# A change to a kernel

A Trainium2 kernel in raw Bass. Each change is traced through the code before it is run; then its result is given, and at the end why.

## The inputs

From the reference program:

~~~python
D_MODEL = 1024
BATCH = 1
SEQ = 512
DEPTH = 2
GRID_W = 64
CTX_LEN = 256
HEAD_DIM = 64
ROPE_BASE = 10000.0
EPS = 1e-6
NEG_INF = -1e30
ATTN_SCALE = HEAD_DIM ** -0.5
Q_BLOCK = 128
CHUNK = 128
A_GROUPS = 4
A_GROUP_DIM = 128
A_WIDTH = A_GROUPS * A_GROUP_DIM
B_HEADS = 4
B_QK_WIDTH = 2 * B_HEADS * HEAD_DIM
B_V_DIM = 2 * HEAD_DIM
B_V_WIDTH = B_HEADS * B_V_DIM
KV_START = 2 * A_WIDTH + B_QK_WIDTH
EVEN_IN = 2 * A_WIDTH + 2 * B_QK_WIDTH + B_V_WIDTH
EVEN_OUT = A_WIDTH + B_V_WIDTH
C_HEADS = 16
C_KV_HEADS = 4
C_GROUP = C_HEADS // C_KV_HEADS
WINDOW = 128
C_Q_WIDTH = C_HEADS * HEAD_DIM
C_KV_WIDTH = C_KV_HEADS * HEAD_DIM
C_IN = C_Q_WIDTH + 2 * C_KV_WIDTH
FFN_HIDDEN = ((8 * D_MODEL + 3 * 256 - 1) // (3 * 256)) * 256
N_EVEN = (DEPTH + 1) // 2
N_ODD = DEPTH // 2
ALPHA = (2 * DEPTH) ** 0.25
BETA = (8 * DEPTH) ** -0.25
LN_EPS = 1e-6
D_FF = ((math.ceil(8 * D_MODEL / 3) + 255) // 256) * 256
RWKV_HEAD = 64
D_A = 3 * D_MODEL // 4
H_A = D_A // RWKV_HEAD
def setup_inputs(seed=0):
    out = dict(first_inputs(seed))
    for name, value in second_inputs(seed + 1).items():
        if name != "x":
            out[name + "_2"] = value
    return out
def setup_inputs(seed=0):
    import zlib
    import numpy as np
    out = dict(_drawn_inputs(seed))
    spreads = {}
    factors = {'norm1_g': 8.0,
     'norm2_g': 6.718,
     'sgu_b': 3.604,
     'diff_lq1': 200.0,
     'diff_lk1': 4.423,
     'diff_lq2': 4.447,
     'diff_subln_g': 8.0,
     'odd_sink': 8.0,
     'final_g': 2.812,
     'ctx_2': 14.806,
     'ada_b_2': 5.44,
     'ev_w2_2': 8.0,
     'ev_a0_2': 8.0,
     'ev_a2_2': 6.339,
     'ev_k_k_2': 170.932,
     'ev_k_a_2': 6.936,
     'ev_r_k_2': 3.054,
     'ev_lnx_g_2': 200.0,
     'ev_lnx_b_2': 200.0,
     'ev_pool_scale_2': 37.187,
     'od_rpb_2': 64.0}
    for name, (base, spread) in spreads.items():
        noise = np.random.default_rng([zlib.crc32(name.encode()), seed]).standard_normal(out[name].shape)
        drawn = base * np.exp(spread * noise) if base else spread * noise
        out[name] = __import__('jax').numpy.asarray(drawn.astype(out[name].dtype))
    for name, factor in factors.items():
        out[name] = (out[name] * factor).astype(out[name].dtype)
    return out
~~~

## The kernel

This version passes the check below. Parts that the changes do not touch are left out, as marked.

~~~python
import math
from contextlib import ExitStack
import concourse.bass as bass
from concourse import mybir
F32 = mybir.dt.float32
F32R = mybir.dt.float32r
ALU = mybir.AluOpType
ACT = mybir.ActivationFunctionType
AX = mybir.AxisListType
P = 128
D = 1024
KC = D // P
# ... lines 13 to 18 left out
HALF = FC // 2
SIDE = 4
RING = 4
SLOT = HALF * P
EPS = 1e-6
GN_EPS = 64e-5
ALPHA = 4 ** 0.25
# ... lines 26 to 28 left out
NCH = TOK // RC
# ... lines 30 to 32 left out
HUGE = 3.0e38
# ... lines 34 to 43 left out
PAIRCOL = {n: c for c, n in enumerate(["mu0r", "mu0k", "mu0v", "mu1r", "mu1k", "mu1v", "w0_0", "w0_1", "a0_0", "a0_1",
# ... lines 45 to 47 left out
NROWS = 784
# ... lines 49 to 61 left out
    def sem(self, name):
        s = self.k.nc.alloc_semaphore(f"{self.name}_{self.k.stage_no}_{name}", num=self.ids.pop(0))
        self.mine.append(s)
        return s
    def sb(self, name, shape, dtype=F32):
        return self.k.tmp.enter_context(self.k.nc.sbuf_tensor(f"{self.name}_{self.k.stage_no}_{name}", shape, dtype))
# ... lines 68 to 75 left out
class Feed:
    def __init__(self, k, plan, ring, name):
        self.plan, self.at = plan, 0
        self.ring = ring
        self.landed = [k.nc.alloc_semaphore(f"{name}_landed{s}") for s in range(RING)]
# ... lines 81 to 83 left out
        for _, n, pattern in plan:
# ... lines 85 to 88 left out
        _, _, pattern = self.plan[stage]
        slot = pattern[j][0]
        before = self.base[stage][slot] + sum(1 for e in pattern[:j] if e[0] == slot)
        return slot, before, sum(1 for e in pattern if e[0] == slot)
    def issue(self, sp, stage, i, ahead=None, only=None):
        for j, (slot, src, mul, off) in enumerate(self.plan[stage][2]):
# ... lines 95 to 119 left out
    def wait(self, pe, i, j):
        slot, before, per = self.count(self.at, j)
        pe.wait_ge(self.landed[slot], 16 * per * i + 16 * (before + 1))
        return slot
# ... lines 124 to 126 left out
        slot, before, per = self.count(self.at, j)
        eng.wait_ge(self.used[slot], per * i + before + 1)
class Split:
    def __init__(self, k, st, slots, width=KC * P):
        self.k, self.slots = k, slots
        self.high = st.sb("high", [P, slots, width], F32R)
        self.low = st.sb("low", [P, slots, width], F32R)
        self.products, self.high_ready = st.sem("products"), st.sem("high_ready")
    def start(self, pe):
        pe.sem_inc(self.products, self.slots)
    def entry(self, i, j, base):
        return len(self.k.feed.plan[self.k.feed.at][2]) * i + base + j
    def write_high(self, act, i, j, base=0):
        feed = self.k.feed
        slot, before, per = feed.count(feed.at, j)
        w = feed.plan[feed.at][2][j][1].shape[2]
        act.wait_ge(feed.landed[slot], 16 * per * i + 16 * (before + 1))
        act.wait_ge(self.products, self.entry(i, j, base) + 1)
        act.activation(self.high[:, j % self.slots, 0:w], feed.ring[:, slot, 0:w], ACT.Copy).then_inc(self.high_ready, 1)
    def write_low(self, pool, i, j, base=0):
        feed = self.k.feed
        slot, before, per = feed.count(feed.at, j)
        w = feed.plan[feed.at][2][j][1].shape[2]
        pool.wait_ge(self.high_ready, self.entry(i, j, base) + 1)
        pool.tensor_tensor(self.low[:, j % self.slots, 0:w], feed.ring[:, slot, 0:w],
                           self.high[:, j % self.slots, 0:w].bitcast(F32), ALU.subtract).then_inc(feed.used[slot], 1)
    def wait(self, pe, i, j):
        feed = self.k.feed
        slot, before, per = feed.count(feed.at, j)
        pe.wait_ge(feed.used[slot], per * i + before + 1)
        return j % self.slots
    def wait_done(self, eng, i, j, base=0):
        eng.wait_ge(self.products, self.entry(i, j, base) + 1 + self.slots)
    def products_of(self, pe, dst, weights, values, first=True, last=True):
        pairs = ((0, 0), (0, 1), (1, 0))
        for n, (a, b) in enumerate(pairs):
            mm = pe.matmul(dst, weights[a], values[b], start=first and n == 0, stop=last and n == 2)
        return mm
class ModulationProducts:
# ... lines 166 to 168 left out
        self.pick4, self.pick = st.sb("mod_pick4", [P, 4, 2]), st.sb("mod_pick", [P, 2])
# ... lines 170 to 179 left out
    def vector(self, dve):
        dve.memset(self.vec[:, :, :], 0.0).then_inc(self.zeroed, 1)
        dve.wait_ge(self.pick_landed, 16)
        for q in (0, 2):
            dve.tensor_tensor(self.pick4[:, q, :], self.pick4[:, q, :], self.pick4[:, q + 1, :], ALU.add)
        dve.drain()
        dve.tensor_tensor(self.pick[:, :], self.pick4[:, 0, :], self.pick4[:, 2, :], ALU.add).then_inc(self.pick_ready, 1)
# ... lines 187 to 191 left out
class SideModulation:
# ... lines 193 to 195 left out
        self.products = ModulationProducts(k, st, names)
        self.rows = st.sb("side_rows", [P, 512])
        self.rows_copied, self.turned = st.sem("side_rows_copied"), st.sem("side_turned")
        self.bank, self.acc = k.ps[:, 6, 0:2 * 48], k.ps[:, 7, :]
    def accumulate(self, pe, i, group):
        side = self.k.side
        if isinstance(group, int) and group == 0:
            pe.wait_ge(self.products.vec_ready, 1)
        else:
            pe.wait_ge(self.rows_copied, group)
        for j in range(4):
            slot = side.wait(pe, i, j)
# ... lines 208 to 210 left out
    def copy(self, dve, i, group):
# ... lines 212 to 214 left out
        dve.tensor_copy(self.rows[:, :], self.acc).then_inc(self.rows_copied, 1)
    def turn(self, pe, group):
        pe.wait_ge(self.rows_copied, group + 1)
        if isinstance(group, int) and group == 0:
            pe.wait_ge(self.products.pick_ready, 1)
# ... lines 220 to 227 left out
def spans(tokens):
    return [(0, LAT, 0), (LAT, TOK, 1)] if tokens == TOK else [(0, LAT, 0)]
class K:
    pass
def program(nc, io, out):
# ... lines 233 to 236 left out
    with ExitStack() as ctx:
        def sb(name, shape):
            return ctx.enter_context(nc.sbuf_tensor(name, shape, F32))
# ... lines 240 to 243 left out
        k.ones = sb("ones", [P, P])
        k.eps = sb("eps", [P, 2])
        k.ps = ctx.enter_context(nc.psum_tensor("ps", [P, 8, 512], F32))
# ... lines 247 to 305 left out
    def __init__(self, k, split, mo_tokens, qkv=None, lora=False):
        self.k, self.split, self.mo_tokens, self.qkv, self.lora = k, split, mo_tokens, qkv, lora
# ... lines 308 to 333 left out
    k.split = split
    k.hn = (new("hn_high", F32R), new("hn_low", F32R)) if split else new("hn", F32)
# ... lines 336 to 397 left out
def modulation(k, c, cc, bias, layer):
    feed = k.feed
    GROUPS = 12
    with ExitStack() as k.tmp, Stage(k, "modulation") as st:
        products = ModulationProducts(k, st, (c, cc))
        rows = st.sb("rows", [P, 2, 512])
        rows_copied, turned, group_read = st.sem("rows_copied"), st.sem("turned"), st.sem("group_read")
        acc, outs = k.ps[:, 0:2, :], k.ps[:, 2, 0:2 * 48]
        norm = rms_stream(k, st, TOK, "mixer", 0, bank=5, r=3)
        loaded = st.sem("stream_loaded")
        sums = StreamSums(k, st, TOK, 5, loaded, 0, [norm.sq[:, c, :] for c in range(4)])
# ... lines 409 to 423 left out
        def _(pe):
# ... lines 425 to 429 left out
            pe.wait_ge(products.vec_ready, 1)
            for g in range(GROUPS):
                if g >= 2:
                    pe.wait_ge(rows_copied, g - 1)
                for j in range(RING):
                    slot = feed.wait(pe, g, j)
# ... lines 436 to 438 left out
                if g == 1:
                    pe.wait_ge(products.pick_ready, 1)
# ... lines 441 to 444 left out
                elif g == KC + 1:
# ... lines 446 to 448 left out
        def _(dve):
            products.vector(dve)
            for g in range(GROUPS):
                feed.wait_done(dve, g, RING - 1)
                if g >= 2:
# ... lines 454 to 460 stand in the diff
            both = outs.rearrange("p (n s) -> p n s", s=2)
            for s in range(2):
                dve.tensor_tensor(k.mod[:, :, s], both[:, :, s], col(k, bias, layer * 48, 48), ALU.add)
    feed.at += 1
def pad_bias(k, sp, zeros):
    sp.dma_start(k.padded.rearrange("(p r) c -> p r c", p=120),
                 zeros[0:120, 0:PADW].unsqueeze(1).to_broadcast([120, 2, PADW])).then_inc(k.bias_sem, 16)
# ... lines 468 to 480 left out
        mm = pe.matmul(k.ps[32 * i:32 * i + 32, bank, 0:q], k.ones[:, 0:32], values[:, q * i:q * (i + 1)], start=first, stop=last)
    return mm
class StreamSums:
    def __init__(self, k, st, tokens, bank, updated, base, squares=None):
        self.k, self.tokens, self.bank, self.updated, self.base, self.sq = k, tokens, bank, updated, base, squares
# ... lines 486 to 491 left out
    def tensor(self, pe, c):
        if self.sq:
            pe.wait_ge(self.squared, c + 1)
            values = self.sq[c % len(self.sq)]
        else:
            pe.wait_ge(self.updated, self.base + c + 1)
            values = self.k.h[:, c, 0:self.tokens]
        quarter_sums(self.k, pe, self.bank, values, self.tokens // 4, c == 0, c == KC - 1).then_inc(self.summed, 1)
# ... lines 500 to 514 stand in the diff
        return self.k.ps[:, bank, 0:self.q]
    def split(self, dve):
        dve.drain()
        dve.tensor_scalar(self.high[:, :], self.factor[:, :], 1.0, None, ALU.mult)
# ... lines 519 to 524 stand in the diff
                cols = slice(a - self.q * i, b - self.q * i)
                pe.matmul(dst[:, a:b], self.pick[:, i, :], self.high[:, cols], start=True, stop=False)
                mm = pe.matmul(dst[:, a:b], self.pick[:, i, :], self.low[:, cols], start=False, stop=True)
# ... lines 528 to 530 left out
class NormedStream:
    def __init__(self, k, st, tokens, scale_at, shift_at, gain, offset=None, kept=False, context=False, by_columns=False,
                 squares=None, root_stays=False, rooted=False, bank=6, r=2):
        self.rooted = rooted
        self.k, self.tokens, self.normed = k, tokens, LAT if context else tokens
        self.scale_at, self.shift_at, self.gain, self.offset = scale_at, shift_at, gain, offset
        self.kept, self.context, self.by_columns = kept, context, by_columns
        self.sums = None if rooted else TokenSums(k, st, self.normed)
# ... lines 539 to 544 left out
        self.high_ready, self.low_ready, self.low_pool = st.sem("norm_stream_high"), st.sem("norm_stream_low"), st.sem("norm_low_pool")
# ... lines 546 to 558 left out
    def wait(self, pe, c):
        if c in self.by_pool:
            pe.wait_ge(self.low_pool, self.by_pool.index(c) + 1)
        else:
            pe.wait_ge(self.low_ready, c + 1 - sum(1 for e in self.by_pool if e < c))
    def after_split(self, pool):
        pool.wait_ge(self.split_ready, 1)
    def gpsimd(self, pool, only=None):
        k, n = self.k, self.tokens
        for c in self.by_pool if only is None else (only,):
            pool.wait_ge(self.high_ready, c + 1)
# ... lines 570 to 581 left out
    def squares(self, act):
        n = self.normed
        for c in range(KC):
            act.wait_ge(self.centred, c + 1)
            if c >= 4:
                act.wait_ge(self.summed, c - 3)
# ... lines 588 to 595 stand in the diff
    def high(self, act, chunks=range(KC)):
        k = self.k
        for c in chunks:
# ... lines 599 to 601 left out
            for a, b, s in spans(self.tokens):
                src = self.sq[:, self.slot(c), a:b]
                dst = self.sq[:, 2 + c % 2, a:b] if self.by_columns else src if c in self.by_pool else k.hn[0][:, c, a:b]
# ... lines 605 to 608 left out
                for to, part in pieces:
                    ins = act.activation(to, part, ACT.Identity, bias=self.shifts[:, c, s:s + 1])
            if self.by_columns or c in self.by_pool:
                act.drain()
                slot = 2 + c % 2 if self.by_columns else c % 4
                ins = act.activation(k.hn[0][:, c, 0:self.tokens], self.sq[:, slot, 0:self.tokens], ACT.Copy)
            ins.then_inc(self.high_ready, 1)
    def slot(self, c):
        return c % 2 if self.by_columns else c % 4
    def low(self, dve, c):
        k = self.k
        dve.wait_ge(self.high_ready, c + 1)
# ... lines 621 to 625 left out
        for a, b, s in spans(self.tokens):
            ins = dve.scalar_tensor_tensor(out=k.hn[1][:, c, a:b], in0=self.sq[:, c % 4, a:b], scalar=self.shifts[:, c, s:s + 1],
                                           in1=k.hn[0][:, c, a:b].bitcast(F32), op0=ALU.add, op1=ALU.subtract)
        ins.then_inc(self.low_ready, 1)
    def scale(self, dve, c):
# ... lines 631 to 634 left out
        for a, b, s in spans(self.tokens):
            dst, src, gain = self.sq[:, self.slot(c), a:b], self.k.h[:, c, a:b], self.gains[:, c, s:s + 1]
            if b > self.normed:
                ins = dve.tensor_scalar(dst, src, gain, None, ALU.mult)
            else:
                ins = dve.scalar_tensor_tensor(out=dst, in0=src, scalar=gain, in1=self.root[:, a:b], op0=ALU.mult, op1=ALU.mult)
        ins.then_inc(self.scaled, 1)
    def centre(self, dve):
        n, sums = self.normed, self.sums
        dve.tensor_scalar(sums.factor[:, :], sums.total(self.bank), -1.0 / D, None, ALU.mult)
        sums.split(dve).then_inc(self.mean_split, 1)
# ... lines 646 to 666 stand in the diff
    def prepare(self, dve):
        k = self.k
        for s in range(2):
            scale = k.mod[:, self.scale_at * KC:(self.scale_at + 1) * KC, s]
            if s and self.context:
                dve.tensor_scalar(self.gains[:, :, s], scale, 1.0, None, ALU.add)
            else:
                dve.scalar_tensor_tensor(out=self.gains[:, :, s], in0=scale, scalar=1.0, in1=self.gain, op0=ALU.add, op1=ALU.mult)
            if self.offset is not None:
                dve.scalar_tensor_tensor(out=self.shifts[:, :, s], in0=scale, scalar=1.0, in1=self.offset, op0=ALU.add, op1=ALU.mult)
        shift = k.mod[:, self.shift_at * KC:(self.shift_at + 1) * KC, :]
        if self.offset is not None:
            dve.drain()
            dve.tensor_tensor(self.shifts[:, :, :], self.shifts[:, :, :], shift, ALU.add)
        else:
            dve.tensor_copy(self.shifts[:, :, :], shift)
        if self.kept:
            dve.tensor_scalar(self.keeps[:, 0, :], self.gain, ALPHA, None, ALU.mult)
            if self.offset is not None:
                dve.tensor_scalar(self.keeps[:, 1, :], self.offset, ALPHA, None, ALU.mult)
# ... lines 687 to 701 left out
    def keep(self, dve):
# ... lines 703 to 707 left out
        if self.context:
            ins = dve.tensor_scalar(k.h[:, :, n:TOK], k.h[:, :, n:TOK], ALPHA, None, ALU.mult)
        for c in range(KC if self.offset is not None else 0):
            ins = dve.tensor_scalar(k.h[:, c, 0:n], k.h[:, c, 0:n], self.keeps[:, 1, c:c + 1], None, ALU.add)
        ins.then_inc(self.keep_done, 1)
# ... lines 713 to 717 left out
    scale_at, shift_at = (1, 0) if which == "mixer" else (4, 3)
    return NormedStream(k, st, tokens, scale_at, shift_at, col(k, "ln_g", n * KC, KC), col(k, "ln_b", n * KC, KC), kept=True, **more)
# ... lines 720 to 737 stand in the diff
        sq = st.sb("sq", [P, 4, TOK])
        mean_split, mean_spread, centred = st.sem("mean_split"), st.sem("mean_spread"), st.sem("centred")
# ... lines 740 to 747 left out
        def _(pe):
# ... lines 749 to 752 left out
                sums.add(pe, 1, sq[:, c % 4, 0:tokens], c == 0, c == KC - 1).then_inc(summed, 1)
            pe.wait_ge(split_ready, 1)
# ... lines 755 to 760 stand in the diff
                    act.wait_ge(summed, c - 3)
                act.activation(sq[:, c % 4, 0:tokens], k.h[:, c, 0:tokens], ACT.Square).then_inc(squared, 1)
            act.wait_ge(var_ready, 1)
            act.activation(sums.factor[:, :], sums.factor[:, :], ACT.Sqrt).then_inc(root_ready, 1)
            for c in range(KC):
                act.wait_ge(scaled, c + 1)
# ... lines 767 to 773 stand in the diff
            for c in range(KC):
                dve.tensor_tensor(k.h[:, c, 0:tokens], k.h[:, c, 0:tokens], mean, ALU.add).then_inc(centred, 1)
            dve.wait_ge(summed, KC)
            dve.tensor_scalar(sums.factor[:, :], sums.total(1), 1.0 / D, EPS, ALU.mult, ALU.add).then_inc(var_ready, 1)
            dve.wait_ge(root_ready, 1)
            dve.reciprocal(sums.factor[:, :], sums.factor[:, :])
# ... lines 780 to 783 left out
def tile_products(k, pe, i, j, dst, src, tokens, split=None, chunks=range(KC), first=True, last=True):
    slot = split.wait(pe, i, j) if split else k.feed.wait(pe, i, j)
    for a, b, _ in spans(tokens):
        for n, c in enumerate(chunks):
            lo, hi = first and n == 0, last and n == len(chunks) - 1
            cols = slice(n * P, (n + 1) * P)
# ... lines 790 to 794 left out
    if split:
        mm.then_inc(split.products, 1)
    else:
        k.feed.done(mm, j)
def token_products(k, pe, i, j, dst, src, tokens, split):
    slot = split.wait(pe, i, j)
    for t in range(tokens // P):
        ts = slice(t * P, (t + 1) * P)
        for c in range(KC):
            cols = slice(c * P, (c + 1) * P)
            mm = split.products_of(pe, dst[:, ts], (src[0][:, c, ts], src[1][:, c, ts]),
                                   (split.high[:, slot, cols], split.low[:, slot, cols]), c == 0, c == KC - 1)
    mm.then_inc(split.products, 1)
def wide_token_products(k, pe, dst, src, t, slots, split):
    ts = slice(t * P, (t + 1) * P)
    for c in range(KC):
        cols = slice(c * P, (c + 1) * P)
        mm = split.products_of(pe, dst, (src[0][:, c, ts], src[1][:, c, ts]),
                               (split.high[:, slots, cols], split.low[:, slots, cols]), c == 0, c == KC - 1)
# ... lines 814 to 820 stand in the diff
        sq = st.sb("sq", [P, 2, tokens]) if squares else None
        sums = StreamSums(k, st, tokens, 6, updated, 0, [sq[:, 0, :], sq[:, 1, :]] if squares else None)
# ... lines 823 to 828 left out
        def _(pool):
            st.clear_last(pool)
            with pool.Fori(0, 2) as i:
                for j in range(4):
                    split.write_low(pool, i, j)
        @st.block.scalar
        def _(act):
            split.write_high(act, 0, 0)
            for c in range(KC):
# ... lines 838 to 843 stand in the diff
                if squares:
                    sums.scalar(act, n)
        @st.block.tensor
        def _(pe):
            split.start(pe)
            split.wait(pe, 0, 0)
            for c in range(KC):
                pe.wait_ge(low_ready, c + 1)
                for a, b, _ in spans(tokens):
                    mm = split.products_of(pe, region(k, 0)[:, a:b], (split.high[:, 0, c * P:(c + 1) * P], split.low[:, 0, c * P:(c + 1) * P]),
                                           (mixed[0][:, c, a:b], mixed[1][:, c, a:b]), c == 0, c == KC - 1)
            mm.then_inc(split.products, 1)
# ... lines 856 to 863 left out
        def _(dve):
            for c in range(KC):
                dve.wait_ge(high_ready, c + 1)
# ... lines 867 to 875 left out
def residual(k, dve, tokens, gate_at, n, r):
    for a, b, s in spans(tokens):
        hs = k.h[:, bass.ds(n, 1), a:b].rearrange("p a t -> p (a t)")
        ins = dve.scalar_tensor_tensor(out=hs, in0=region(k, r)[:, a:b], scalar=k.mod[:, bass.ds(n + gate_at * KC, 1), s],
                                       in1=hs, op0=ALU.mult, op1=ALU.add)
    return ins
def feed_forward(k, tokens, gate_at, squares, stream, next_c=None, next_bias=None):
# ... lines 883 to 889 stand in the diff
            k.tmp = rest
        hid = st.sb("hid_high", [P, HALF, tokens], F32R), st.sb("hid_low", [P, HALF, tokens], F32R)
# ... lines 892 to 897 left out
        sums = StreamSums(k, st, tokens, 4, y_free, 10, [gate] if squares else None)
# ... lines 899 to 914 left out
        def _(pool):
            st.clear_last(pool)
            for h in range(2):
                for at, e in sections(h):
                    feed.at = at
                    if feed.plan[at][1] > 1:
                        with pool.Fori(0, feed.plan[at][1]) as i:
                            for j in range(4):
                                split.write_low(pool, i, j, e)
# ... lines 924 to 930 stand in the diff
            feed.at = base
        @st.block.tensor
        def _(pe):
            split.start(pe)
            for h in range(2):
                (first, _), (up, _), (down, _) = sections(h)
                def chunk(i, p, n):
                    pe.wait_ge(gated, n + (HALF * h + 1))
                    tile_products(k, pe, i, 2 * p, GATE, k.hn, tokens, split)
                    pe.wait_ge(multiplied, n + (HALF * h + 1))
                    tile_products(k, pe, i, 2 * p + 1, UPR, k.hn, tokens, split)
# ... lines 942 to 965 left out
                slot = split.wait(pe, 0, 0)
# ... lines 967 to 972 left out
                mm.then_inc(split.products, 1)
# ... lines 974 to 982 left out
        def _(act):
            act.sem_inc(gated, 1)
            for h in range(2):
                (first, e), (up, e1), (down, e2) = sections(h)
                def store_high(n):
                    act.wait_ge(multiplied, n + (HALF * h + 2))
                    act.activation(hid[0][:, bass.ds(n, 1), :].rearrange("p a t -> p (a t)"), whole,
                                   ACT.Copy).then_inc(hid_high_ready, 1)
# ... lines 991 to 997 left out
                else:
# ... lines 999 to 1001 left out
                    norm.high(act)
                    if next_c:
                        sm.products.scalar(act)
# ... lines 1005 to 1010 left out
                        split.write_high(act, i, 2 * p + 1, e1)
                        gate_chunk(i, p, e1)
# ... lines 1013 to 1018 stand in the diff
                    if h and squares:
                        sums.scalar(act, n)
            feed.at = base
        @st.block.vector
        def _(dve):
            dve.sem_inc(multiplied, 1)
            dve.sem_inc(y_free, 2)
            for h in range(2):
                (first, e), (up, e1), (down, e2) = sections(h)
                def chunk(i, p, n, eb):
# ... lines 1029 to 1032 left out
                    high = hid[0][:, bass.ds(n, 1), :].rearrange("p a t -> p (a t)").bitcast(F32)
                    dve.tensor_tensor(hid[1][:, bass.ds(n, 1), :].rearrange("p a t -> p (a t)"), whole, high,
                                      ALU.subtract).then_inc(hid_low_ready, 1)
# ... lines 1036 to 1042 stand in the diff
                if next_c:
                    sm.copy(dve, 0, 6 * h)
                if h == 0 and norm.kept:
# ... lines 1046 to 1072 left out
def project_in(k, name, work, slots, q_tokens, rope=False, more=None, stream=None):
    feed = k.feed
    T = TOK // P
    entries, at = [], 0
    for _, tiles, _ in work:
# ... lines 1078 to 1081 left out
    with ExitStack() as k.tmp, Stage(k, name) as st:
        split = Split(k, st, slots)
        norm = stream(st) if stream else None
# ... lines 1085 to 1102 left out
        @st.block.gpsimd
        def _(pool):
# ... lines 1105 to 1112 stand in the diff
        @st.block.tensor
        def _(pe):
# ... lines 1115 to 1127 left out
            for n, (kind, tiles, _) in enumerate(work):
                if kind == "v":
                    for e in range(len(tiles)):
                        split.wait(pe, 0, entries[n] + e)
                    first = entries[n] % slots
                    for t in range(T):
# ... lines 1134 to 1139 left out
                        else:
                            mm.then_inc(split.products, len(tiles))
# ... lines 1142 to 1154 left out
        def _(act):
# ... lines 1156 to 1166 left out
            for n, (kind, tiles, first) in enumerate(work):
                last = entries[n] + len(tiles) - 1
                if kind == "v":
                    if norm and norm.kept and not groups:
                        act.wait_ge(norm.keep_done, 1)
                    for t in range(T):
# ... lines 1173 to 1177 left out
                        act.activation(k.v[:, t, P * first:P * (first + len(tiles))], k.ps[:, bank, 0:P * len(tiles)],
                                       ACT.Copy).then_inc(values_copied, 1)
                    groups += 1
                    refill(n)
                else:
                    split.wait_done(act, 0, last)
                    refill(n)
                    dst, tokens, scale = place(n)
                    src, again = region(k, ranks[n] % 2, tokens), dst.shape[1] - tokens
                    if again:
                        act.activation(dst[:, tokens:tokens + again], src[:, 0:again], ACT.Copy, scale=scale)
                    act.activation(dst[:, 0:tokens], src, ACT.Copy, scale=scale).then_inc(feature_copied, 1)
# ... lines 1190 to 1196 stand in the diff
                split.write_low(dve, 0, 0)
            if rope:
                dve.wait_ge(landed, 48)
                for f, n in enumerate(features):
# ... lines 1201 to 1209 left out
class PairAttention:
# ... lines 1211 to 1219 left out
        self.sums = st.sb("sums", [P, 2, 2])
# ... lines 1221 to 1235 left out
    def tensor(self, pe):
        k, steps = self.k, self.steps
        before = 2 if self.narrow else 1
        def scores(n):
            step = steps[n]
            if n >= before:
                pe.wait_ge(self.max_ready, 2 * (n - before) + 2)
            for at, (a, b, key) in enumerate(step["parts"]):
                for s in range(2):
                    rows = slice(64 * s, 64 * s + 64)
# ... lines 1246 to 1258 left out
        def values(n):
            step = steps[n]
            pe.wait_ge(self.turned_ready, 2 * n + 2)
            if step["first"] and step["pair"] >= 2:
                pe.wait_ge(self.out_read, step["pair"] - 1)
            tiles = step["values"]
# ... lines 1265 to 1280 left out
    def prepare(self, dve, n, s, parts, bound=HUGE):
        dve.wait_ge(self.scores_done, 2 * n + s + 1)
        if n:
            dve.wait_ge(self.exp_done, 2 * n + s - 1)
        for m, (a, b, added) in enumerate(parts):
            last = m == len(parts) - 1
            least = self.negmax[:, n % 2, s:s + 1] if last else self.least[:, n % 2, s:s + 1]
            ins = dve.tensor_tensor_reduce(self.scores[:, s, self.lead + a:self.lead + b], self.score_area(n, s)[:, a:b], added,
                                           -1.0, bound, ALU.add, ALU.min, least)
            if last:
                ins.then_inc(self.max_ready, 1)
            else:
                dve.drain()
                bound = least
# ... lines 1295 to 1305 left out
    def scalar(self, act):
# ... lines 1307 to 1314 left out
        def copy(n, s):
# ... lines 1316 to 1319 left out
            act.activation(self.turned[:, n % 2, s, 0:P * len(steps[n]["blocks"])], area, ACT.Copy).then_inc(self.turned_ready, 1)
# ... lines 1321 to 1331 left out
        dst, src = self.k.mo[:, pair, :], self.out(pair)
# ... lines 1333 to 1335 left out
def gating_mlp(k):
    nc, feed = k.nc, k.feed
    T, G = TOK // P, 4
    with Stage(k, "gating") as st:
        split = Split(k, st, 5)
        norm = rms_stream(k, st, TOK, "mixer", 0, rooted=True, r=3, squares=k.mo[:, 0:4, :])
        u, v = k.q, k.v
        wst = st.sb("wst", [P, G, P])
        rows = st.sb("rows", [P, NROWS])
# ... lines 1345 to 1354 left out
        def _(sp):
            sp.dma_start(wst[:, :, :], k.io["sgu_wt"]).then_inc(landed, 16)
            sp.dma_start(rows[:, :], k.io["rows"].partition_broadcast(P)).then_inc(landed, 16)
# ... lines 1358 to 1369 left out
        def _(pe):
# ... lines 1371 to 1384 left out
            for e in range(1, 5):
                split.wait(pe, 0, e)
            for t in range(T):
                if t >= 4:
                    pe.wait_ge(v_ready, t - 3)
                wide_token_products(k, pe, k.ps[:, t % 4, :], k.hn, t, slice(1, 5), split).then_inc(v_done, 1)
            pe.sem_inc(split.products, 4)
# ... lines 1392 to 1400 left out
        def _(act):
# ... lines 1402 to 1420 left out
            act.activation(rstd[:, :, :], mv[:, :, :, 1], ACT.Sqrt, bias=k.eps[:, 0:1]).then_inc(root_ready, 1)
# ... lines 1422 to 1424 left out
        def _(dve):
# ... lines 1426 to 1433 left out
            ins.then_inc(var_ready, 1)
# ... lines 1435 to 1437 left out
            for g in range(G):
# ... lines 1439 to 1441 left out
                ins.then_inc(normed, 1)
# ... lines 1443 to 1453 left out
def diff_attention(k):
    H, T = 4, TOK // P
    N = H * T
    with Stage(k, "diff") as st:
        ident, ident_landed = st.sb("ident", [P, P]), st.sem("ident_landed")
        rows, rows_landed = st.sb("rows", [P, NROWS]), st.sem("rows_landed")
# ... lines 1460 to 1466 left out
        sums, ratio = st.sb("sums", [P, 2, N]), st.sb("ratio", [P, 2, 2])
        o, osq = st.sb("o", [P, N, P]), st.sb("osq", [P, T, P])
        squares, scale = st.sb("squares", [P, N]), st.sb("scale", [P, N])
# ... lines 1470 to 1633 left out
def window_attention(k):
    with Stage(k, "window") as st:
        mask, = constants(k, st, "window_mask")
        rows, sinks = st.sb("rows", [P, NROWS]), st.sb("sinks", [P, 16])
        landed = st.sem("constants_landed")
        steps = []
        for pair in range(8):
            kc = pair // 4
            for t in range(4):
# ... lines 1643 to 1651 left out
                steps.append(dict(n=n, pair=pair, first=t == 0, cols=slice(t * P, (t + 1) * P), parts=parts,
                                  q=k.q[:, pair, t * P:(t + 1) * P], blocks=range(0, n, P),
                                  values=[(k.v[:, tile, P * kc:P * (kc + 1)], slice(0, P)) for tile in tiles],
                                  mask=mask[:, (0 if left else P):(0 if left else P) + n]))
        att = PairAttention(k, st, steps, 640, 1)
        N = len(steps)
# ... lines 1658 to 1661 left out
        def _(sp):
            sp.dma_start(mask[:, :], k.io["window_mask"]).then_inc(landed, 16)
            sp.dma_start(rows[:, :], k.io["rows"].partition_broadcast(P)).then_inc(landed, 16)
# ... lines 1665 to 1677 left out
        def _(dve):
            def prepare(n):
                step = steps[n]
                for s in range(2):
                    bound = sink(step["pair"], s)
                    if step["first"]:
                        if n:
                            dve.wait_ge(att.exp_done, 2 * n + s - 1)
                        dve.tensor_copy(att.scores[:, s, 0:1], bound)
                    att.prepare(dve, n, s, [(0, step["n"], step["mask"])], bound)
# ... lines 1688 to 1699 left out
def load_column_mask(k, sp):
    for kind, g in MASK_BLOCKS:
        a, b = max(16 * g - 8, 0), min(16 * g + 24, GRID_W)
        at = a - (16 * g - 8)
        for half in range(2):
            for r in range(8):
                row, rows = 64 * half + 8 * r, 16 * g + 8 * half
                sp.dma_start(k.column_mask[row:row + 8, kind, at:at + b - a],
                             k.io["column_mask"][rows:rows + 8, a:b]).then_inc(k.mask_sem, 16)
def neighbourhood_attention(k):
    LEFT = {0: [(128, 256), (64, 128)], 1: [(128, 384)], 2: [(256, 512)], 3: [(384, 512), (0, 64)]}
    AT, WIDTH = (256, 0, 0, 448), (192, 256, 256, 192)
    with Stage(k, "neighbour") as st:
# ... lines 1713 to 1716 left out
        for pair in range(8):
            for g in range(4):
# ... lines 1719 to 1728 left out
                steps.append(dict(n=at, pair=pair, first=g == 0, cols=slice(g * P, (g + 1) * P), g=g, parts=parts,
                                  q=k.q[:, pair, 64 + g * P:64 + (g + 1) * P], blocks=[at for at, _, _ in blocks],
                                  values=[(tile, rows) for _, tile, rows in blocks]))
        att = PairAttention(k, st, steps, 512, 0)
        N = len(steps)
# ... lines 1734 to 1777 left out
        def _(dve):
            def prepare(n):
                pair, g = steps[n]["pair"], steps[n]["g"]
                for s in range(2):
                    if g == 0:
                        dve.wait_ge(bias_ready, 2 * pair + s + 1)
                    w = WIDTH[g]
                    added = bias[:, pair % 2, s, AT[g]:AT[g] + w]
                    att.prepare(dve, n, s, [(0, w, added), (w, w + CTX, zeros[:, :])])
# ... lines 1787 to 1796 left out
def shift_mix(dve, dst, raw, own, before, after):
    for op in range(3):
        for a, n, off in ((0, LAT, 1), (LAT, CTX, LAT + 2)):
            d = dst[:, a:a + n]
            if op == 0:
                ins = dve.tensor_scalar(d, raw[:, off:off + n], own, None, ALU.mult)
            else:
                o = off - 1 if op == 1 else off + 1
                ins = dve.scalar_tensor_tensor(out=d, in0=raw[:, o:o + n], scalar=before if op == 1 else after, in1=d,
# ... lines 1806 to 1811 left out
def lora_and_pooling(k):
    feed = k.feed
    wide_high, wide_low, gate = k.lora
    with Stage(k, "lora") as st:
        inputs = k.mo[:, 0:2, :]
        wd, ad, gd = inputs[:, 0, :], inputs[:, 1, :], gate[:, :]
        split = Split(k, st, 2)
# ... lines 1819 to 1829 left out
        zeroed, copied, mixed, landed, pooled_ready, products = (st.sem("zeroed"), st.sem("copied"), st.sem("mixed"),
                                                                 st.sem("landed"), st.sem("pooled_ready"), st.sem("pool_products"))
        saved, high_ready = st.sem("stream_saved"), st.sem("wide_high_ready")
# ... lines 1833 to 1841 left out
            sp.wait_ge(saved, 16)
        @st.block.gpsimd
# ... lines 1844 to 1850 stand in the diff
            pool.memset(raw[:, :, :], 0.0).then_inc(zeroed, 1)
            for j in range(2, 5):
                split.write_low(pool, 0, j)
        @st.block.tensor
        def _(pe):
# ... lines 1856 to 1858 left out
            tile_products(k, pe, 0, 2, region(k, 2), k.hn, TOK, split)
            pe.wait_ge(norm.keep_done, 1)
            tile_products(k, pe, 0, 3, region(k, 3), k.hn, TOK, split)
# ... lines 1862 to 1871 left out
            mm.then_inc(products, 1)
        @st.block.scalar
        def _(act):
# ... lines 1875 to 1879 left out
            for at, j in enumerate(LORA_ORDER):
# ... lines 1881 to 1883 left out
                for a, n, off in (((0, LAT, 1), (LAT, CTX, LAT + 2)) if j < 3 else seqs):
                    dst = raw[:, j, off:off + n] if j < 3 else pads[0][:, j - 3, off:off + n]
                    ins = act.activation(dst, region(k, at % 4)[:, a:a + n], ACT.Copy)
                ins.then_inc(copied, 1)
            act.wait_ge(mixed, 3)
            act.activation(wide_high[:, 1, :], ad, ACT.Copy).then_inc(high_ready, 1)
# ... lines 1890 to 1892 left out
            act.activation(wide_high[:, 0, :], wd, ACT.Copy).then_inc(high_ready, 1)
            act.wait_ge(products, 1)
            for j in range(2):
                act.activation(k.mo[:, 6 + j, :], region(k, 1 + j), ACT.Identity, scale=col(k, "pool_scale", j))
# ... lines 1897 to 1903 stand in the diff
            dve.tensor_scalar(own[:, :], own[:, :], -1.0, 1.0, ALU.mult, ALU.add)
            dve.drain()
            dve.wait_ge(copied, 2)
            for n, (left, right) in enumerate(((1, 0), (1, 1), (2, 2), (4, 4))):
# ... lines 1908 to 1922 left out
            for a, n, off in seqs:
                ins = dve.tensor_tensor(pooled[:, :, a:a + n], pooled[:, :, a:a + n], pads[0][:, :, off:off + n], ALU.subtract)
            ins.then_inc(pooled_ready, 1)
# ... lines 1926 to 1928 left out
            for n, m in enumerate((1, 0)):
                dve.wait_ge(high_ready, n + 1)
# ... lines 1931 to 1933 left out
class HeadSums:
    def __init__(self, k, st):
        self.k = k
        self.bones, self.pick = st.sb("bones", [P, P]), st.sb("pick", [P, 4, P])
        self.zeroed, self.landed = st.sem("pick_zeroed"), st.sem("bones_landed")
    def clear(self, pool):
        pool.memset(self.pick[:, :, :], 0.0).then_inc(self.zeroed, 1)
# ... lines 1941 to 1947 left out
    def wait(self, eng):
        eng.wait_ge(self.landed, 144)
# ... lines 1950 to 1963 left out
def rwkv_in(k):
# ... lines 1965 to 1967 left out
    with Stage(k, "rwkv_in") as st:
        split = Split(k, st, 4)
        sums = HeadSums(k, st)
# ... lines 1971 to 1976 left out
        rooted, inverted, spread, unit_ready = st.sem("rooted"), st.sem("inverted"), st.sem("spread"), st.sem("unit_ready")
# ... lines 1978 to 1998 left out
        def _(pool):
            st.clear_last(pool)
            sums.clear(pool)
            for e in range(1, 3 * PAIRS):
                split.write_low(pool, 0, e)
                if e == 1:
                    for at in (0, LAT + 1, TOK + 2):
                        ins = pool.memset(raw[:, :, at:at + 1], 0.0)
                    ins.then_inc(padded, 1)
        @st.block.tensor
        def _(pe):
# ... lines 2010 to 2013 left out
            for i in range(PAIRS):
# ... lines 2015 to 2021 left out
                if i == 0:
                    sums.wait(pe)
# ... lines 2024 to 2029 left out
        def _(act):
# ... lines 2031 to 2034 left out
            for i in range(PAIRS):
                for m in range(3):
# ... lines 2037 to 2043 left out
                    act.activation(raw[:, m, LAT + 2:TOK + 2], region(k, t % 3)[:, LAT:TOK], ACT.Copy).then_inc(copied, 1)
                    if m == 1:
# ... lines 2046 to 2048 left out
                        act.activation(sq[:, :], mix[:, i % 2, KEY, :], ACT.Square,
                                       scale=par[:, i, PAIRCOL["k_k"]:PAIRCOL["k_k"] + 1]).then_inc(squared, 1)
# ... lines 2051 to 2053 left out
                act.activation(root[:, :], k.ps[:, 6, 0:QT], ACT.Sqrt).then_inc(rooted, 1)
        @st.block.vector
        def _(dve):
# ... lines 2057 to 2067 left out
            for i in range(PAIRS):
# ... lines 2069 to 2077 left out
                dve.wait_ge(rooted, i + 1)
# ... lines 2079 to 2084 left out
def rwkv_pairs(k):
# ... lines 2086 to 2088 left out
    GR = NCH // 2
# ... lines 2090 to 2095 left out
        sums = HeadSums(k, st)
# ... lines 2097 to 2104 left out
        eps, zeros = st.sb("eps", [P, 1]), st.sb("zeros", [P, P])
# ... lines 2106 to 2119 left out
        factor = st.sb("factor", [P, 2, 2, NCH])
# ... lines 2121 to 2617 left out
            def centre(j, d):
                dve.drain()
                middle = fade[:, :, RC // 2]
                dve.tensor_tensor(grow[:, :, :], fade[:, :, :], middle.unsqueeze(2).to_broadcast([P, NCH, RC + 1]),
                                  ALU.subtract).then_inc(S["cum_ready"], 1)
# ... lines 2623 to 2895 left out
~~~

## The check

Each version is built for the chip and then run in the instruction-level simulator with its race detector on. The run must end, and the outputs must be finite and agree with the reference within bounds. A version can fail by a data race, a semaphore race, a deadlock, NaN or inf, wrong values, a read of memory that it has not written, or a refusal by the build. The simulator fills memory that was never written with NaN and refuses most reads of bytes that still belong to an earlier tile.

## Change 1, to the kernel above

~~~diff
--- before.py
+++ after.py
@@ -454,7 +454,6 @@
                     dve.wait_ge(turned, g - 1)
                 dve.tensor_copy(rows[:, g % 2, :], acc[:, g % 2, :]).then_inc(rows_copied, 1)
                 if g == KC:
-                    norm.sums.build(dve)
                     dve.wait_ge(sums.summed, KC)
                     norm.factor(dve)
             dve.wait_ge(turned, GROUPS)
@@ -500,15 +499,16 @@
 class TokenSums:
     def __init__(self, k, st, tokens):
         self.k, self.n, self.q = k, tokens, tokens // 4
-        self.pick = st.sb("pick", [P, 4, P], F32R)
+        self.pick, self.picks_ready = st.sb("pick", [P, 4, P], F32R), st.sem("picks_ready")
         self.factor = st.sb("factor", [P, self.q])
         self.high, self.low = st.sb("factor_high", [P, self.q], F32R), st.sb("factor_low", [P, self.q], F32R)
-    def build(self, dve):
-        dve.tensor_scalar(self.pick[:, :, :], self.k.ones[:, :].unsqueeze(1).to_broadcast([P, 4, P]), 0.0, None, ALU.mult)
-        dve.drain()
+    def build(self, act):
+        act.activation(self.pick[:, :, :], self.k.ones[:, :].unsqueeze(1).to_broadcast([P, 4, P]), ACT.Copy, scale=0.0)
+        act.drain()
         for i in range(4):
             rows = slice(32 * i, 32 * i + 32)
-            dve.tensor_scalar(self.pick[rows, i, :], self.k.ones[rows, :], 1.0 / 32, None, ALU.mult)
+            ins = act.activation(self.pick[rows, i, :], self.k.ones[rows, :], ACT.Copy, scale=1.0 / 32)
+        ins.then_inc(self.picks_ready, 1)
     def add(self, pe, bank, values, first, last):
         return quarter_sums(self.k, pe, bank, values, self.q, first, last)
     def total(self, bank):
@@ -519,6 +519,7 @@
         dve.drain()
         return dve.tensor_tensor(self.low[:, :], self.factor[:, :], self.high[:, :].bitcast(F32), ALU.subtract)
     def spread(self, pe, dst):
+        pe.wait_ge(self.picks_ready, 1)
         for i in range(4):
             edges = [self.q * i] + [e for e in (512,) if self.q * i < e < self.q * (i + 1)] + [self.q * (i + 1)]
             for a, b in zip(edges, edges[1:]):
@@ -588,8 +589,11 @@
             act.activation(self.sq[:, c % 4, 0:n], self.k.h[:, c, 0:n], ACT.Square).then_inc(self.squared, 1)
     def scalar(self, act):
         if self.offset is not None:
+            self.sums.build(act)
             self.squares(act)
         self.roots(act)
+        if self.offset is None:
+            self.sums.build(act)
     def roots(self, act):
         act.wait_ge(self.var_ready, 1)
         act.activation(self.sums.factor[:, :], self.sums.factor[:, :], ACT.Sqrt).then_inc(self.root_ready, 1)
@@ -646,21 +650,22 @@
         dve.wait_ge(self.mean_spread, 1)
         for c in range(KC):
             dve.tensor_tensor(self.k.h[:, c, 0:n], self.k.h[:, c, 0:n], self.root, ALU.add).then_inc(self.centred, 1)
-    def vector(self, dve):
-        if not self.rooted:
-            self.sums.build(dve)
-            if self.offset is not None:
-                self.centre(dve)
-            else:
-                self.factor(dve)
-        self.prepare(dve)
+    def vector(self, dve, weights=None):
         if self.offset is not None:
+            self.centre(dve)
             dve.wait_ge(self.summed, KC)
-            self.factor(dve)
+        if self.rooted:
+            self.prepare(dve)
+        else:
+            self.factor(dve, self.prepare)
+        if weights:
+            weights()
         self.apply(dve)
-    def factor(self, dve):
+    def factor(self, dve, meanwhile=None):
         sums = self.sums
         dve.tensor_scalar(sums.factor[:, :], sums.total(self.bank), 1.0 / D, EPS, ALU.mult, ALU.add).then_inc(self.var_ready, 1)
+        if meanwhile:
+            meanwhile(dve)
         dve.wait_ge(self.root_ready, 1)
         dve.reciprocal(sums.factor[:, :], sums.factor[:, :])
         sums.split(dve).then_inc(self.split_ready, 1)
@@ -720,18 +725,29 @@
 def early_products(k, pe, norm, split, tiles):
     LAG = 2
     for step in range(KC + LAG * (len(tiles) - 1)):
-        if step < KC:
-            norm.wait(pe, step)
-        for n, (e, dst, tokens) in enumerate(tiles):
-            c = step - LAG * n
-            if not 0 <= c < KC:
-                continue
-            slot, cols = split.wait(pe, 0, e) if c == 0 else e % split.slots, slice(c * P, (c + 1) * P)
-            for a, b, _ in spans(tokens):
-                mm = split.products_of(pe, dst[:, a:b], (split.high[:, slot, cols], split.low[:, slot, cols]),
-                                       (k.hn[0][:, c, a:b], k.hn[1][:, c, a:b]), c == 0, c == KC - 1)
-            if c == KC - 1:
-                mm.then_inc(split.products, 1)
+        for low in range(2):
+            if step < KC and low:
+                norm.wait(pe, step)
+            elif step < KC:
+                pe.wait_ge(norm.high_ready, step + 1)
+            for n, (e, dst, tokens) in enumerate(tiles):
+                c = step - LAG * n
+                if not 0 <= c < KC:
+                    continue
+                if c == 0 and low:
+                    split.wait(pe, 0, e)
+                elif c == 0:
+                    pe.wait_ge(split.high_ready, e + 1)
+                slot, cols = e % split.slots, slice(c * P, (c + 1) * P)
+                for a, b, _ in spans(tokens):
+                    high, values = split.high[:, slot, cols], k.hn[0][:, c, a:b]
+                    if low:
+                        pe.matmul(dst[:, a:b], split.low[:, slot, cols], values, start=False, stop=False)
+                        mm = pe.matmul(dst[:, a:b], high, k.hn[1][:, c, a:b], start=False, stop=c == KC - 1)
+                    else:
+                        pe.matmul(dst[:, a:b], high, values, start=c == 0, stop=False)
+                if c == KC - 1 and low:
+                    mm.then_inc(split.products, 1)
 def layer_norm(k, tokens, which, bank):
     with ExitStack() as k.tmp, Stage(k, "layernorm") as st:
         sums = TokenSums(k, st, tokens)
@@ -755,6 +771,7 @@
             sums.spread(pe, rstd).then_inc(spread, 1)
         @st.block.scalar
         def _(act):
+            sums.build(act)
             for c in range(KC):
                 act.wait_ge(centred, c + 1)
                 if c >= 4:
@@ -767,7 +784,6 @@
                 act.activation(k.h[:, c, 0:tokens], k.h[:, c, 0:tokens], ACT.Identity, scale=g[:, c:c + 1], bias=b[:, c:c + 1])
         @st.block.vector
         def _(dve):
-            sums.build(dve)
             dve.tensor_scalar(sums.factor[:, :], sums.total(bank), -1.0 / D, None, ALU.mult)
             sums.split(dve).then_inc(mean_split, 1)
             dve.wait_ge(mean_spread, 1)
@@ -814,7 +830,7 @@
     return mm
 def project_out(k, tokens, gate_at, squares, restore=False):
     with ExitStack() as k.tmp, Stage(k, "project") as st:
-        split = Split(k, st, 2)
+        split, table = Split(k, st, 2), st.sb("table", [P, 1])
         mixed = st.sb("mixed_high", [P, KC, tokens], F32R), st.sb("mixed_low", [P, KC, tokens], F32R)
         high_ready, low_ready = st.sem("mixed_high_ready"), st.sem("mixed_low_ready")
         updated, restored = st.sem("stream_updated"), st.sem("stream_restored")
@@ -838,6 +854,7 @@
                 act.activation(mixed[0][:, c, :], k.mo[:, c, 0:tokens], ACT.Copy).then_inc(high_ready, 1)
                 if c == 1:
                     split.write_high(act, 0, 1)
+            act.activation(table[:, :], k.eps[:, 0:1], ACT.Sqrt)
             for n in range(KC):
                 if n + 2 < KC:
                     split.write_high(act, (n + 2) // 4, (n + 2) % 4)
@@ -883,7 +900,7 @@
     feed, side = k.feed, k.side
     FIRST, UP, DOWN = 2, 4 * (HALF // 2), 8
     with ExitStack() as k.tmp, Stage(k, "feed") as st:
-        split = Split(k, st, 2, SLOT)
+        split, table = Split(k, st, 2, SLOT), st.sb("table", [P, 1])
         with ExitStack() as front:
             rest, k.tmp = k.tmp, front
             norm = stream(st)
@@ -924,7 +941,7 @@
                     else:
                         if e == 0:
                             norm.after_split(pool)
-                        for j in range(2):
+                        for j in range(2 if e else 1, 2):
                             split.write_low(pool, 0, j, e)
                         if e == 0:
                             norm.gpsimd(pool)
@@ -1013,6 +1030,8 @@
                 feed.at = down
                 split.write_high(act, 0, 0, e2)
                 store_high(HALF - 1)
+                if h:
+                    act.activation(table[:, :], k.eps[:, 0:1], ACT.Sqrt)
                 for n in range(DOWN):
                     if n + 1 < DOWN:
                         split.write_high(act, (n + 1) // 4, (n + 1) % 4, e2)
@@ -1036,7 +1055,7 @@
                     dve.drain()
                 feed.at, side.at = first, side_base + 2 * h
                 if h == 0:
-                    norm.vector(dve)
+                    norm.vector(dve, lambda: split.write_low(dve, 0, 0))
                     if next_c:
                         sm.products.vector(dve)
                 chunk(0, 0, 0, e)
@@ -1105,8 +1124,7 @@
             st.clear_last(pool)
             if norm:
                 norm.after_split(pool)
-                for e in range(2):
-                    split.write_low(pool, 0, e)
+                split.write_low(pool, 0, 1)
                 norm.gpsimd(pool)
             for e in range(2 if norm else 1, at):
                 split.write_low(pool, 0, e)
@@ -1190,7 +1208,7 @@
         @st.block.vector
         def _(dve):
             if norm:
-                norm.vector(dve)
+                norm.vector(dve, lambda: split.write_low(dve, 0, 0))
                 if norm.kept:
                     norm.keep(dve)
             else:
@@ -1844,7 +1862,6 @@
         def _(pool):
             st.clear_last(pool)
             norm.after_split(pool)
-            split.write_low(pool, 0, 0)
             split.write_low(pool, 0, 1)
             norm.gpsimd(pool)
             pool.memset(pads[0][:, :, :], 0.0)
@@ -1897,7 +1914,7 @@
         @st.block.vector
         def _(dve):
             mu = lambda d, j: col(k, "mu_lora", 3 * d + j)
-            norm.vector(dve)
+            norm.vector(dve, lambda: split.write_low(dve, 0, 0))
             norm.keep(dve)
             dve.tensor_tensor(own[:, :], col(k, "mu_lora", 0, 3), col(k, "mu_lora", 3, 3), ALU.add)
             dve.drain()
~~~

### Trace

1. The hunks in order.
 - `modulation`: `norm.sums.build(dve)` removed at g == KC.
 - `TokenSums`: `build` moves from vector to scalar, with new semaphore `picks_ready` on `pick` [P, 4, P]; `spread` waits for it on the PE.
 - `NormedStream.scalar`: `build(act)` before `squares` with an offset, after `roots` without one.
 - `vector`/`factor`: `prepare` runs between `var_ready` and `root_ready`; a `weights` callback runs before `apply`.
 - `early_products`: each step becomes a high pass and a low pass, waiting on `norm.high_ready` and `split.high_ready`.
 - `layer_norm`: build moves to act.
 - `project_out` and `feed_forward`: `table` [P, 1] and one Sqrt activation each.
 - `feed_forward` pool: `range(2)` becomes `range(2 if e else 1, 2)`; vector gets the callback for entry 0.
 - `project_in`, `lora_and_pooling`: entry 0's low write moves from pool to vector.

2. Is `build` on ScalarE legal and ordered? It reads `k.ones` in SBUF and writes F32R in SBUF with `ACT.Copy` and an immediate scale, a form `project_in` also uses. The full clear is followed by `act.drain()`, then four disjoint row blocks starting at 0, 32, 64 and 96. Only the last carries `then_inc(self.picks_ready, 1)`. The Trainium skill's tensor engine page gives ScalarE a strict FIFO queue, so the last increment follows the others. The values 0 and 1/32 are exact. `spread` waits for 1, and both spreads of an offset stream meet it. This closes.

3. Who builds in `modulation`? With no offset, `scalar` runs `roots` and then `build`, and the PE's spread would wait for `picks_ready`. The act block is left out, so whether it calls `scalar` or `roots` directly cannot be settled. The same applies to the stage's pool of semaphore ids, which gives up one more entry.

4. Does moving `prepare` break a read? `factor` writes `sums.factor`, raises `var_ready`, runs `prepare`, waits for `root_ready`, takes the reciprocal, then calls `sums.split(dve)`, which opens with `dve.drain()`. `prepare` writes gains, shifts and keeps, none of which `factor` touches. `apply` comes after the drain. The rooted path keeps prepare before apply. Closed.

5. `early_products`, tile n = 0, step 0: the high pass waits `norm.high_ready` ≥ 1 and `split.high_ready` ≥ e + 1, then issues high × high with start=True. The low pass waits `norm.wait` and `split.wait`, then issues low × high and high × low with start=False. At a middle step such as c = 4, no start is set. At c = 7 the last product of each span has stop=True, and the low pass increments `products` once. These are the same three products per chunk as before, and each span opens once. Steps from 8 on skip the norm waits, whose values are already reached. Closed.

6. Entry 0's low write on vector: `write_low(dve, 0, 0)` waits `high_ready` ≥ 1, reads the ring and `high`, writes `low[:, 0]`, and increments `used`. Pool skips entry 0 in `project_in` and in lora, so each entry has one writer. A later pool write to that low slot waits for a `high_ready` that act raises only after `products` shows the PE finished. The non-norm path of `project_in` has `split.write_low(dve, 0, 0)` too. Whether act writes entry 0's high before it needs `scaled` lies in left-out lines. Nothing printed contradicts it.

7. `table`: a one-column tile written once, from `k.eps`, and never read. In the feed the write is under `if h:`, so one write again. No reader or second writer exists. Closed.

8. The pool loop in `feed_forward`: `for j in range(2 if e else 1, 2): split.write_low(pool, 0, j, e)`. The conditional is the first argument. For e = 0 this is `range(1, 2)`: j = 1, and vector's callback supplies j = 0. For e nonzero it is `range(2, 2)`, which has no trips. Before the change both j = 0 and j = 1 were written whatever e was.

9. Does this branch occur with e nonzero? It is the else of `if feed.plan[at][1] > 1`, so it serves sections with a single trip. The constants are `FIRST, UP, DOWN = 2, 4 * (HALF // 2), 8`. FFN hidden is 2816 columns, 22 chunks, HALF = 11, so UP = 20 entries, five trips of four, and DOWN = 8 is two trips of four. The first section has two entries and one trip. It occurs for h = 0 and h = 1. For h = 0, e = 0. The stage's `products` and `high_ready` counters run over both halves, and `entry` adds `base`; act's and PE's own counts carry `HALF * h`. The branch also runs `norm.gpsimd(pool)` only for `e == 0`, which belongs to the norm done once in h = 0. By these sizes h = 1 starts at e = 30. The body of `sections` is left out, but an e of 0 at h = 1 would make pool repeat the norm's low writes over already finished data, and would make the cumulative waits stale.

10. Does another engine supply those two low writes? Vector's callback is inside `if h == 0: norm.vector(dve, lambda: split.write_low(dve, 0, 0))`. For h = 1 vector goes straight on to `chunk(0, 0, 0, e)`. That chunk is unchanged and pool previously did both writes, so a write there would have counted `used` twice. Nobody writes entries 30 and 31.

11. What follows at h = 1? The PE reaches its first tile, whose `split.wait` is `pe.wait_ge(feed.used[slot], per * i + before + 1)`. The increment for entry 30 is absent. Can a later increment fill it? Pool moves to the up section, where its first `write_low` waits `high_ready` ≥ 33 for entry 32. Act's `write_high` for entry 32 waits `products` ≥ 33. `start` gave 2 and thirty entries gave 30, total 32; the 33rd is entry 30's product, for which the PE waits. The cycle is PE on `used`, pool on `high_ready`, act on `products`, PE. Vector waits on the products as well. The ring cannot refill either, since the slot is never marked used. This holds on every schedule.

12. Ranking: the unseen callers of steps 3 and 6 are only possible faults. The empty range of steps 8 to 11 is certain once the second half of the feed stage begins, and it leaves no wrong data before that, since the engines stop. The forecast is a hang in `feed_forward` at h = 1, with the PE waiting on a `feed.used` count that no instruction raises.

Verdict before the run: it deadlocks (chance of passing: 3 in 100).

### Result

The version deadlocked.

~~~text
DeadlockException: Deadlock detected!
simulate(): machine quiescent with 42 timeline(s) still parked — deadlock:
  core 0 I-4079: parked on SemWait { wait: SyncWait { sync_type: semaphore, id: 114, ant_name: Some("weights_used0"), wait_mode: sem_ge_imm, wait_value: Some(28), wait_reg: None }, receive_overhead_ns: 0 }
  core 0 I-4271: parked on SemWait { wait: SyncWait { sync_type: semaphore, id: 127, ant_name: Some("feed_7_high_ready"), wait_mode: sem_ge_reg, wait_value: None, wait_reg: Some("Pool_tmp_4268") }, receive_overhead_ns: 35 }
  core 0 I-5276: parked on SemWait { wait: SyncWait { sync_type: semaphore, id: 114, ant_name: Some("weights_used0"), wait_mode: sem_ge_imm, wait_value: Some(28), wait_reg: None }, receive_overhead_ns: 29 }
~~~

## Trying a fix

Steps 8 to 11 found it. `weights_used0` at 28 is the ring-slot count that the missing low write at h = 1 should raise; the Pool wait on `feed_7_high_ready` is likely the up loop. Pool must again write both entries when e is nonzero. `project_in`'s start of 2 is sound.

~~~diff
--- before.py
+++ after.py
@@ -942,5 +942,5 @@
                         if e == 0:
                             norm.after_split(pool)
-                        for j in range(2 if e else 1, 2):
+                        for j in range(0 if e else 1, 2):
                             split.write_low(pool, 0, j, e)
                         if e == 0:
~~~

With e = 0 pool still writes only entry 1, beside vector's entry 0; with e = 30 it writes both, so each entry has one low write and one `used` increment, and the cycle opens. No tile or semaphore is added. The risk is a fault in later stages that the hang hid, such as `lora_and_pooling`, where left-out act lines must raise `high_ready` before needing `scaled`. Vector's placement follows the old pool order, so a pass is likely. Chance of passing: 80 in 100.

The patched version passed the check.

The run confirms that the second half now gets its low writes and that the check finds no other fault in the later stages. It does not test the patched version on a chip. The patch cures the fault, adds no extra order and gives up nothing of the change: vector keeps entry 0 at h = 0. The printed code shows no other place to mend. The Pool wait takes its count from a register, which fits the printed `pool.Fori` branch; that this is the up loop, and the try's e = 30, rest on the left-out body of `sections`.

## Why change 1 failed

The deciding rule comes from the code: a `wait_ge` passes only if some instruction raises the count. Before the change, pool wrote both entries of the single-trip section in both halves, so vector's `if h == 0:` had no part in those counts. A chip would hang too, since the increments are absent from the program (not run).

The trace in hindsight. The forecast was right. Step 8 decided it by evaluating the range, and steps 9 to 11 carried it to the cycle; their numbers agree with the printed code. Step 9 inferred e = 30 because the body of `sections` is left out, and step 11's remark on vector's waits also rests on left-out lines. The doubts of steps 3 and 6 (who builds in `modulation`, and the place of entry 0's high write) are settled for the simulator: the patched version keeps those parts unchanged and passed.

To carry over. When work that raises a semaphore count is handed to another engine for only some passes of a loop, evaluate the new range for every other pass and name the engine that raises each count there.
